# A change to a kernel

A Trainium2 kernel in Tile. Each change is traced through the code before it is run; then its result is given, and at the end why.

## The inputs

From the reference program:

~~~python
D_MODEL = 1024
BATCH = 1
SEQ = 512
DEPTH = 2
N_MIXERS = 2
N_HGRN_LAYERS = (DEPTH + 1) // 2
N_DSA_LAYERS = DEPTH // 2
HGRN_EXPAND = 128
HGRN_HEADS = D_MODEL // HGRN_EXPAND
HGRN_DK = HGRN_EXPAND
HGRN_DV = D_MODEL // HGRN_HEADS
HGRN_CHUNK = 32
ATT_HEADS = 16
ATT_HEAD_DIM = D_MODEL // ATT_HEADS
ATT_KV_HEADS = 2
ATT_GROUP = ATT_HEADS // ATT_KV_HEADS
IDX_HEADS = 8
IDX_HEAD_DIM = 64
TOPK_MAX = 256
Q_BLOCK = 128
DSA_SPLITS = (ATT_HEADS * ATT_HEAD_DIM, ATT_KV_HEADS * ATT_HEAD_DIM, ATT_KV_HEADS * ATT_HEAD_DIM,
              IDX_HEADS * IDX_HEAD_DIM, IDX_HEAD_DIM, IDX_HEADS)
DSA_IN_WIDTH = sum(DSA_SPLITS)
REL_BUCKETS = 32
REL_MAX_DIST = 128
D_FF = 2816
CONV_WIDTH = 3
EPS = 1e-6
NEG_BIG = -1e30
TINY = 1e-30
N_MIXERS_2 = 3
GRID_W = 64
N_HEADS = 16
HEAD_DIM = D_MODEL // N_HEADS
N_KV_HEADS = 4
ROPE_THETA = 10000.0
HY_ORDER = 2
HY_EMB_DIM = 33
HY_FILTER_WIDTH = 64
HY_FAST_DECAY = 0.3
HY_SLOW_DECAY = 1.5
HY_TARGET = 1e-2
S5_GROUP = 16
def setup_inputs(seed=0):
    out = dict(first_inputs(seed))
    for name, value in second_inputs(seed + 1).items():
        if name != "x":
            out[name + "_2"] = value
    return out
def setup_inputs(seed=0):
    import zlib
    import numpy as np
    out = dict(_drawn_inputs(seed))
    spreads = {}
    factors = {'rel_bias': 4.501,
     'ffn_conv_b': 3.834,
     'norm1_g_2': 4.652,
     'norm2_g_2': 6.547,
     'final_g_2': 2.957,
     'attn_q_gain_2': 8.0,
     'attn_k_gain_2': 8.0,
     'hy_conv_b_2': 4.749,
     'hy_f_b1_2': 4.105,
     'hy_f_b2_2': 3.017,
     'hy_f_freq_2': 8.0,
     'ffn_conv_b_2': 8.0}
    for name, (base, spread) in spreads.items():
        noise = np.random.default_rng([zlib.crc32(name.encode()), seed]).standard_normal(out[name].shape)
        drawn = base * np.exp(spread * noise) if base else spread * noise
        out[name] = __import__('jax').numpy.asarray(drawn.astype(out[name].dtype))
    for name, factor in factors.items():
        out[name] = (out[name] * factor).astype(out[name].dtype)
    return out
~~~

## The kernel

This version passes the check below. Parts that the changes do not touch are left out, as marked.

~~~python
from contextlib import ExitStack
import numpy as np
import concourse.bass as bass
from concourse import mybir
F32 = mybir.dt.float32
F32R = mybir.dt.float32r
BF16 = mybir.dt.bfloat16
I32 = mybir.dt.int32
AF = mybir.ActivationFunctionType
ALU = mybir.AluOpType
AX = mybir.AxisListType
PSUM = bass.MemoryType.PSUM
T = 512
D = 1024
KC = D // 128
# ... lines 16 to 20 left out
def _col(v):
    return np.ascontiguousarray(np.asarray(v).reshape(-1, 128).T)
def _tiles(w, width=128, depth=8):
    rows, cols = w.shape
    out = []
    for c in range(0, cols, width):
        for k in range(0, rows, depth * 128):
            b = w[k : k + depth * 128, c : c + width]
            b = b.reshape(-1, 128, b.shape[1]).transpose(1, 0, 2)
            out.append(b.reshape(-1))
    return np.concatenate(out)
def _level_masks():
    s = np.arange(128)[:, None]
    out = []
    for lv in (1, 2, 4, 8, 16, 32):
        t = np.arange(128).reshape(-1, 2, lv)[:, 1].reshape(1, -1)
        out.append(np.tile((t // lv == s // lv + 1)[:, None], (1, 4, 1)))
    return np.stack(out, 1).astype(np.int32)
def _bias_picks():
    n = np.maximum(255 - np.arange(384), 0)
    far = 16 + (np.log(np.maximum(n, 16).astype(np.float32) / np.float32(16)) / np.float32(np.log(8.0)) * 16).astype(np.int32)
    bucket = np.where(n < 16, n, np.minimum(far, 31))
    out = np.zeros((32, 384), np.float32)
    out[31] = 1.0
    out[bucket, np.arange(384)] -= 1.0
    return out
def _rope():
    inv = np.float32(1.0) / np.float32(10000.0) ** (np.arange(16, dtype=np.float32) / np.float32(16))
    row = np.repeat(np.arange(T // 64, dtype=np.float32), 64)[None] * inv[:, None]
    col = np.tile(np.arange(64, dtype=np.float32), T // 64)[None] * inv[:, None]
    ang = np.concatenate([row, col], 0).astype(np.float32).astype(np.float64)
    both = np.stack([np.cos(ang), np.sin(ang)], 1).astype(np.float32)
    return np.ascontiguousarray(np.tile(both, (4, 1, 1)))
def _parity(m):
    return np.ascontiguousarray(m.reshape(2, 128, 2, -1).transpose(1, 2, 0, 3))
# ... lines 56 to 66 stand in the diff
    w = f32(2.0 * np.pi) * np.arange(T, dtype=f32) / f32(T)
    ang = (w[:, None] * np.linspace(1e-4, 15, 16).astype(f32)[None]).astype(np.float64)
    z = np.concatenate([t, np.cos(ang), -np.sin(ang)], 1).astype(f32)
    deltas = np.abs(np.linspace(np.log(1e-2) / 1.5, np.log(1e-2) / 0.3, D)).astype(f32)
    decay = np.exp((-t * deltas[None]).astype(np.float64)).astype(f32)
    zt = _parity(z).transpose(3, 1, 2, 0).reshape(33, T)
    dec = _parity(decay).reshape(128, 4, 2, 512).transpose(2, 1, 0, 3)
    return np.ascontiguousarray(zt), np.ascontiguousarray(dec)
def _pack(inp):
    g = {k: np.asarray(v) for k, v in inp.items()}
    a = {}
    a["xT"] = np.ascontiguousarray(g["x"][0].T)
    a["ident"] = np.eye(128, dtype=np.float32)
    a["masks"] = _level_masks()
    w = g["hgrn_w_in"][0].reshape(D, 4, 4, 256)
    a["w_hg"] = np.concatenate([_tiles(w[:, j, grp]) for grp in range(4) for j in (1, 0, 2, 3)])
    a["w_hgo"] = _tiles(g["hgrn_w_out"][0])
    a["norms"] = np.concatenate(
        [_col(g[n][i]) for i in range(2) for n in ("attn_norm", "ffn_norm")]
# ... lines 86 to 88 left out
    a["hg_cols"] = np.concatenate([_col(g["hgrn_lower_bounds"][0]), _col(g["hgrn_gate_norm"][0])], 1)
    for layer in range(2):
        up = g["ffn_w_up"][layer]
        a[f"w_up{layer}"] = np.concatenate(
# ... lines 93 to 95 left out
        a[f"w_dn{layer}"] = np.concatenate([_tiles(dn[a * 128 : b * 128]) for a, b in PARTS])
        a[f"ff_cols{layer}"] = np.concatenate(
# ... lines 98 to 101 left out
    a["w_dsa"] = np.concatenate([_tiles(w[:, 1280:1792]), _tiles(w[:, 1024:1280]), _tiles(w[:, :1024])])
# ... lines 103 to 105 left out
    up = np.triu(np.ones((128, 128), np.float32), 1)
    a["future"] = np.concatenate([up * np.float32(-1e30), up * np.float32(1e30)], 1)
    for layer in range(2):
        up = g["ffn_w_up_2"][layer]
        a[f"w_up{layer}_2"] = np.concatenate(
# ... lines 111 to 113 left out
        a[f"w_dn{layer}_2"] = np.concatenate([_tiles(dn[a * 128 : b * 128]) for a, b in PARTS])
        a[f"ff_cols{layer}_2"] = np.concatenate(
            [_col(g["ffn_conv_w_2"][layer][i]) for i in range(3)] + [_col(g["ffn_conv_b_2"][layer])], 1
        )
        a[f"ada_cols{layer}"] = np.concatenate(
            [_col(g["norm1_g_2"][layer]), _col(g["norm2_g_2"][layer]), _col(g["ada_b_2"][layer])], 1
        )
        a[f"ada_w{layer}"] = np.ascontiguousarray(g["ada_w_2"][layer])
    w = g["attn_w_qkv_2"][0]
    eo = lambda m: m.reshape(D, -1, 4, 32, 2).transpose(0, 1, 4, 2, 3).reshape(D, -1)
    a["w_at"] = np.concatenate([_tiles(eo(w[:, 1024:1280])), _tiles(w[:, 1280:]), _tiles(eo(w[:, :1024]))])
    a["w_ato"] = _tiles(g["attn_w_o_2"][0])
    gains = [np.tile(g[f"attn_{n}_gain_2"][0][o::2], 4) for n in "qk" for o in (0, 1)]
    a["at_cols"] = np.ascontiguousarray(np.stack(gains, 1))
    a["rope"] = _rope()
    a["sel4"] = np.kron(np.eye(4, dtype=np.float32), np.full((32, 1), 1 / 64, np.float32))
    a["w_hy"] = _tiles(g["hy_w_in_2"][0])
    a["w_hyo"] = _tiles(g["hy_w_out_2"][0])
    a["hy_cols"] = np.concatenate(
        [_col(g["hy_conv_w_2"][0][i]) for i in range(3)] + [_col(g["hy_conv_b_2"][0])], 1
    )
    two = lambda v: np.concatenate([v, v], -1)
    a["hy_w1"] = g["hy_f_w1_2"][0]
    a["hy_w2"] = two(g["hy_f_w2_2"][0])
    a["hy_mlp"] = np.stack([two(g[f"hy_f_{n}_2"][0]) for n in ("b1", "b2", "freq")], 1)
    w3 = g["hy_f_w3_2"][0].reshape(64, 2, 2, 2, 512).transpose(1, 3, 2, 0, 4)
    a["hy_w3"] = np.concatenate([w3, w3], 3)
    a["hy_skip"] = g["hy_skip_2"][0].reshape(2, 2, 1, 512)
    a["waves"], a["waves_inv"] = _waves()
    a["hy_z"], a["hy_decay"] = _positions()
    return a
class _Core:
    def __init__(self, tc, A, es):
        self.tc, self.nc, self.A = tc, tc.nc, A
        nc = self.nc
        P = lambda name, bufs, **k: es.enter_context(tc.tile_pool(name=name, bufs=bufs, reuse_waits="tile", **k))
        self.const = P("const", 1)
        self.xp = P("xres", 1)
        self.raw = P("wraw", 4)
        self.wh = P("wh", 3)
        self.wl = P("wl", 3)
        self.hp = P("acts", 1)
        self.sm = P("small", 2)
        self.s1 = P("small1", 1)
        self.ps = P("ps", 4, space=PSUM)
        self.px = P("px", 4, space=PSUM)
        self.x = self.xp.tile([128, KC, T], F32, name="x", tag="x")
        xv = A["xT"].rearrange("(c p) t -> p c t", p=128)
        for c in range(KC):
            nc.sync.dma_start(self.x[:, c], xv[:, c])
        self.ident = self.const.tile([128, 128], F32, name="ident")
        nc.gpsimd.dma_start(self.ident, A["ident"])
        self.ones = self.const.tile([128, 1], F32, name="ones")
        nc.vector.memset(self.ones, 1.0 / D)
        self.one = self.const.tile([128, 1], F32, name="one")
# ... lines 169 to 173 left out
        self.filtered = False
        self.spec = P("spec", 1, space=bass.MemoryType.DRAM).tile([2, 2, 2, 128, 2, 2, 512], F32, name="spec")
        self.mods = {}
        self.mhalf = self.const.tile([128, 16], F32, name="mhalf")
        nc.vector.memset(self.mhalf, -0.5)
    def cols(self, name, pool=None):
        ap = self.A[name]
        t = (pool or self.const).tile(list(ap.shape), F32, name=name)
        self.nc.gpsimd.dma_start(t, ap)
        return t
    def tick(self):
        if self.gens:
            try:
                next(self.gens[0])
            except StopIteration:
                self.gens.pop(0)
    def drain(self):
        while self.gens:
# ... lines 192 to 208 stand in the diff
        nc.tensor.matmul(ps, hi[:, s], xh, start=first, stop=False)
        nc.tensor.matmul(ps, lo[:, s], xh, start=False, stop=False)
        nc.tensor.matmul(ps, hi[:, s], xl, start=False, stop=last)
    def block(self, act, nk=KC, width=128):
        w = self.weight(nk * width)
        ps = self.ps.tile([128, T], F32, name="ps")
        xh, xl = act
        for k in range(nk):
            s = slice(k * width, k * width + width)
            self.mm3(ps[:width], w, s, xh[:, k], xl[:, k], k == 0, k == nk - 1)
        return ps
    def split(self, hi, lo, src):
        self.nc.scalar.activation(hi, src, AF.Copy)
        self.nc.vector.tensor_tensor(lo, src, hi.bitcast(F32), op=ALU.subtract)
    def square(self, c):
        nc = self.nc
        if c == 0:
            self.acc = self.s1.tile([128, T], F32, name="acc")
            nc.scalar.activation(self.acc, self.x[:, 0], AF.Square)
            return
        sq = self.sm.tile([128, T], F32, name="sq")
        nc.scalar.activation(sq, self.x[:, c], AF.Square)
        if c < KC - 1:
            nc.vector.tensor_tensor(self.acc, self.acc, sq, op=ALU.add)
        else:
            self.sq = sq
    def mean(self, sq):
        p = self.px.tile([128, 4], F32, name="px")
        for t in range(4):
            self.nc.tensor.matmul(p[:, t : t + 1], sq[:, t * 128 : t * 128 + 128], self.ones, start=True, stop=True)
        return p
    def means(self, most, last):
        nc = self.nc
        m = self.sm.tile([128, 4], F32, name="most")
        nc.vector.tensor_scalar(m, self.mean(most), EPS, None, op0=ALU.add)
        v = self.sm.tile([128, 4], F32, name="msq")
        nc.vector.tensor_tensor(v, self.mean(last), m, op=ALU.add)
        return v
    def rsqrt(self, v):
        r = self.sm.tile([128, 4], F32, name="rstd", bufs=4)
        self.nc.gpsimd.tensor_tensor(r, v, self.mhalf[:, :4], op=ALU.pow)
        return r
    def rstd(self):
        return self.rsqrt(self.means(self.acc, self.sq))
    def wide(self, r):
        p = self.px.tile([128, T], F32, name="px")
        for t in range(4):
            self.nc.tensor.matmul(
                p[:, t * 128 : t * 128 + 128], r[:, t : t + 1].broadcast_to([128, 128]), self.ident, start=True, stop=True
# ... lines 258 to 264 left out
        return self.hp.tile([128, KC, T], F32R, name="xh"), self.hp.tile([128, KC, T], F32R, name="xl")
    def gained(self, act, c, gain):
        nc = self.nc
        xh, xl = act
        nc.scalar.activation(xh[:, c], self.x[:, c], AF.Copy, scale=gain)
        nc.vector.scalar_tensor_tensor(xl[:, c], self.x[:, c], gain, xh[:, c].bitcast(F32), op0=ALU.mult, op1=ALU.subtract)
# ... lines 271 to 278 left out
    def begin2(self, gain, shift, R):
        nc = self.nc
        act = xh, xl = self.acts()
        for c in range(KC):
            h = self.sm.tile([128, T], F32, name="hn")
# ... lines 284 to 286 left out
            nc.vector.tensor_tensor(xl[:, c], h, xh[:, c].bitcast(F32), op=ALU.subtract)
# ... lines 288 to 293 left out
def _ada(k, layer):
    nc, A = k.nc, k.A
# ... lines 296 to 298 left out
    w = A[f"ada_w{layer}"].rearrange("(c p) n -> p c n", p=128)
    ca = k.const.tile([128, KC], F32, name="ca")
    nc.scalar.activation(ca, k.gains[6], AF.Silu)
    with k.tc.tile_pool(name="ada", bufs=2, reuse_waits="tile") as pool:
        for i in range(6):
            acc = pool.tile([128, D], F32, name="adacc")
            for c in range(KC):
                raw = pool.tile([128, D], F32, name="adraw")
                nc.gpsimd.dma_start(raw, w[:, c, i * D : i * D + D])
                if c == 0:
                    nc.vector.tensor_scalar(acc, raw, ca[:, 0:1], None, op0=ALU.mult)
                else:
                    nc.vector.scalar_tensor_tensor(acc, raw, ca[:, c : c + 1], acc, op0=ALU.mult, op1=ALU.add)
                yield
            p = k.px.tile([128, KC], F32, name="px")
# ... lines 314 to 323 left out
            yield
def _hgrn(k):
    nc, tc, x = k.nc, k.tc, k.x
    cols = k.cols("hg_cols")
    with ExitStack() as es:
        P = lambda name, bufs, **kw: es.enter_context(tc.tile_pool(name=name, bufs=bufs, reuse_waits="tile", **kw))
        one = P("hg1", 1)
        b2 = P("hg2", 2)
        b3 = P("hg3", 4)
        masks = one.tile([128, 6, 4, 64], I32, name="masks")
        nc.gpsimd.dma_start(masks, k.A["masks"])
        identi = k.ident.bitcast(I32)[:, None, :].broadcast_to([128, 4, 128])
        lb = one.tile([128, KC], F32, name="lb")
        oml = one.tile([128, KC], F32, name="oml")
        raw = cols[:, 0:8]
        nc.vector.tensor_tensor(lb, raw, raw, op=ALU.subtract)
# ... lines 340 to 343 left out
        nc.vector.tensor_tensor(lb, ex, ex, op=ALU.subtract)
# ... lines 345 to 351 left out
        k.stream("w_hg")
        for grp in range(4):
            H = []
            for b in range(2):
# ... lines 356 to 363 left out
                nc.scalar.activation(kk, kk, AF.Copy, scale=oml[:, h : h + 1])
# ... lines 365 to 367 left out
                H.append(s)
            for b, s in enumerate(H):
# ... lines 370 to 375 left out
            def scores(s, m, lv):
                p = k.px.tile([128, 4, 64 if lv else 128], F32, name="px")
                for c in range(4):
                    cc = slice(c * 128, c * 128 + 128)
# ... lines 380 to 393 left out
            lv = 1
# ... lines 395 to 402 left out
                        p = k.px.tile([64, 4, 64], F32, name="px")
# ... lines 404 to 409 left out
                        p = k.px.tile([128, 256], F32, name="px")
# ... lines 411 to 417 left out
                        p = k.px.tile([128, 2, 256], F32, name="px")
# ... lines 419 to 440 left out
                p = k.px.tile([128, 4, 128], F32, name="px")
# ... lines 442 to 473 left out
                on = b2.tile([128, 4, 128], F32, name="on")
                for t in range(4):
                    nc.scalar.activation(on[:, t], s["o"][:, t], AF.Copy, scale=ro[:, b * 4 + t : b * 4 + t + 1])
                p = k.px.tile([128, T], F32, name="px")
# ... lines 478 to 488 left out
def _dsa_bias(k, pool):
    nc, A = k.nc, k.A
    near = pool.tile([128, 17, 256], F32, name="near")
    nc.gpsimd.memset(near[:, 0], 0.0)
    with ExitStack() as es:
        P = lambda name, bufs, **kw: es.enter_context(k.tc.tile_pool(name=name, bufs=bufs, **kw))
# ... lines 495 to 499 left out
        p = k.px.tile([16, 384], F32, name="px")
# ... lines 501 to 509 left out
def _dsa(k):
    nc, tc, x = k.nc, k.tc, k.x
    with ExitStack() as es:
        P = lambda name, bufs, **kw: es.enter_context(tc.tile_pool(name=name, bufs=bufs, reuse_waits="tile", **kw))
        one = P("ds1", 1)
        qp = P("dsq", 17)
        b2 = P("ds2", 2)
# ... lines 517 to 523 left out
        def parts(ps, n, scale=1.0):
            f = b4.tile([128, T], F32, name="f")
            nc.vector.scalar_tensor_tensor(f[:n], ps[:n], scale, R[:n], op0=ALU.mult, op1=ALU.mult)
            hi = one.tile([128, T], F32R, name="fh")
            lo = one.tile([128, T], F32R, name="fl")
# ... lines 529 to 549 left out
        f, hi, lo = parts(k.block(act, width=72), 72)
        ki = doubled(hi, lo, 0)
        p = k.px.tile([128, 4, 72], F32, name="px")
# ... lines 553 to 565 left out
                p = k.px.tile([128, T], F32, name="px")
# ... lines 567 to 588 left out
        f, hi, lo = parts(k.block(act), 128)
        kd = [doubled(hi, lo, 0), doubled(hi, lo, 64)]
        vT = b4.tile([128, T], F32, name="f")
        ps = k.block(act)
        nc.vector.tensor_tensor(vT, ps, R, op=ALU.mult)
        p = k.px.tile([128, 4, 128], F32, name="px")
# ... lines 595 to 606 left out
        for tt in range(4):
            w = (tt + 1) * 128
            nw = min(w, 256)
            for half in range(2):
                po = k.ps.tile([128, 4, 128], F32, name="ps")
# ... lines 612 to 617 left out
                        p = k.px.tile([128, T], F32, name="px")
# ... lines 619 to 646 left out
                        p = k.ps.tile([128, T], F32, name="ps")
# ... lines 648 to 664 left out
                p = k.px.tile([128, 4, 128], F32, name="px")
# ... lines 666 to 676 left out
                tk = slice(tt * 128, tt * 128 + 128)
# ... lines 678 to 685 left out
def _ffn_causal(k, layer):
    nc, tc, x = k.nc, k.tc, k.x
    with ExitStack() as es:
        P = lambda name, bufs, **kw: es.enter_context(tc.tile_pool(name=name, bufs=bufs, reuse_waits="tile", **kw))
        wk = P("ffw", 2)
        one = P("ff1", 1)
        cw = k.cols(f"ff_cols{layer}", one).rearrange("p (i j) -> p i j", i=4)
        act, r, R = k.begin(k.gains[2 * layer + 1])
        def conv(ps, j, nm):
            h = wk.tile([128, T + 2], F32, name="h" + nm)
            nc.gpsimd.memset(h[:, 0:2], 0.0)
            nc.vector.tensor_tensor(h[:, 2:], ps, R, op=ALU.mult)
            t = wk.tile([128, T], F32, name="t" + nm)
            nc.scalar.activation(t, h[:, 2:], AF.Identity, scale=cw[:, 2, j : j + 1], bias=cw[:, 3, j : j + 1])
            nc.vector.scalar_tensor_tensor(t, h[:, 1 : T + 1], cw[:, 1, j : j + 1], t, op0=ALU.mult, op1=ALU.add)
            nc.vector.scalar_tensor_tensor(t, h[:, 0:T], cw[:, 0, j : j + 1], t, op0=ALU.mult, op1=ALU.add)
            return t
        up, dn = 0, 0
        for j0, j1 in PARTS:
            ah = one.tile([128, 8, T], F32R, name="ah")
            al = one.tile([128, 8, T], F32R, name="al")
# ... lines 707 to 726 left out
def _between(k):
    with k.tc.tile_pool(name="btw", bufs=1, reuse_waits="tile") as pool:
        _between_norms(k, pool)
def _between_norms(k, pool):
# ... lines 731 to 734 left out
    for c in range(KC):
        for i, scale in enumerate((1.0, fn[:, c : c + 1])):
            last = c == KC - 1
            if c == 0 or last:
                sq = pool.tile([128, T], F32, name=f"sq{i}{c}")
                parts[i].append(sq)
            else:
                sq = k.sm.tile([128, T], F32, name="sq")
# ... lines 743 to 761 left out
def _attention(k):
# ... lines 763 to 767 left out
    with ExitStack() as es:
        P = lambda name, bufs, **kw: es.enter_context(tc.tile_pool(name=name, bufs=bufs, reuse_waits="tile", **kw))
        one = P("at1", 1)
        qp = P("atq", 16)
        b2 = P("at2", 2)
# ... lines 773 to 775 left out
        nc.gpsimd.dma_start(rope, k.A["rope"])
        cos, sin = rope[:, 0], rope[:, 1]
        def rotated(ge, go, scale):
            pe, po = k.block(act), k.block(act)
            ms = k.px.tile([128, 4, 4], F32, name="px")
            e, o = (b2.tile([128, T], F32, name=n) for n in ("ev", "od"))
            sq = []
            for m, p in ((e, pe), (o, po)):
                nc.scalar.activation(m, p, AF.Copy)
                q = b2.tile([128, T], F32, name="t1")
                nc.scalar.activation(q, m, AF.Square)
                sq.append(q)
            for t in range(4):
                for i in range(2):
                    nc.tensor.matmul(ms[:, t], sq[i][:, t * 128 : t * 128 + 128], sel, start=i == 0, stop=i == 1)
# ... lines 791 to 796 left out
            p = k.px.tile([128, T], F32, name="px")
            for t in range(4):
                nc.tensor.matmul(p[:, t * 128 : t * 128 + 128], rx[:, t], k.ident, start=True, stop=True)
            nc.vector.scalar_tensor_tensor(e, e, ge, p, op0=ALU.mult, op1=ALU.mult)
            nc.vector.scalar_tensor_tensor(o, o, go, p, op0=ALU.mult, op1=ALU.mult)
            out = b2.tile([128, 4, T], F32R, name="qs", bufs=1)
            for i, (c0, c1, op) in enumerate(((cos, sin, ALU.subtract), (sin, cos, ALU.add))):
                a = b2.tile([128, T], F32, name="t1")
                b = b2.tile([128, T], F32, name="t2", bufs=3)
# ... lines 806 to 808 left out
                k.split(out[:, i], out[:, 2 + i], a)
            return out
        def place(d, i, src):
            eng = nc.gpsimd if i == 3 else nc.sync
            eng.dma_start(d[i * 32 : i * 32 + 32].bitcast(F32), src.bitcast(F32))
        k.stream("w_at")
        ks = rotated(gc[:, 2:3], gc[:, 3:4], 1.0)
        kd = []
        for kv in range(4):
            pair = []
            for z in range(2):
# ... lines 820 to 822 left out
                pair.append(d)
            kd.append(pair)
        v = one.tile([128, 4, 4, 192], F32, name="v")
        nc.gpsimd.memset(v, 0.0)
        for j in range(2):
            ps = k.block(act)
            vT = b2.tile([128, T], F32, name="t1")
            nc.scalar.activation(vT, ps, AF.Copy)
            p = k.px.tile([128, 4, 128], F32, name="px")
            for c in range(4):
                nc.tensor.transpose(p[:, c], vT[:, c * 128 : c * 128 + 128], k.ident)
            for z in range(2):
                nc.scalar.activation(v[:, 2 * j + z, :, 64:128], p[:, :, z * 64 : z * 64 + 64], AF.Copy)
        q = []
        for j in range(4):
            qs = rotated(gc[:, 0:1], gc[:, 1:2], 0.125)
            for z in range(4):
# ... lines 840 to 842 left out
                q.append(d)
        oh, ol = k.acts()
        for pr in range(8):
            kv = pr // 2
            po = k.ps.tile([128, T], F32, name="ps")
            den = b2.tile([128, 4, 2], F32, name="den")
            for t in range(4):
                for e in range(2):
                    h = 2 * pr + e
                    p = k.px.tile([128, T], F32, name="px")
# ... lines 853 to 855 left out
                    mx = b2.tile([128, 1], F32, name="mx", bufs=4)
                    nc.vector.tensor_reduce(mx, p, axis=AX.X, op=ALU.max, negate=True)
                    pb = b2.tile([128, T], F32, name="pb", bufs=3)
                    nc.scalar.activation(pb, p, AF.Exp, bias=mx, accum_out=den[:, t, e : e + 1])
                    p = k.ps.tile([128, T], F32, name="ps")
                    for c in range(4):
                        nc.tensor.transpose(p[:, c * 128 : c * 128 + 128], pb[:, c * 128 : c * 128 + 128], k.ident)
                    pt = b2.tile([128, T], F32, name="pt", tag="t2", bufs=3)
                    if e:
                        nc.vector.tensor_copy(pt, p)
                    else:
                        nc.scalar.activation(pt, p, AF.Copy)
# ... lines 868 to 880 left out
            p = k.px.tile([128, T], F32, name="px")
            for t in range(4):
                nc.tensor.matmul(p[:, t * 128 : t * 128 + 128], rx[:, t], k.ident, start=True, stop=True)
            rw = one.tile([128, T], F32, name="rw")
            nc.scalar.activation(rw, p, AF.Copy)
            nc.vector.tensor_tensor(rw, po, rw, op=ALU.mult)
            k.split(oh[:, pr], ol[:, pr], rw)
        k.stream("w_ato")
# ... lines 889 to 891 left out
def _ffn_gated(k, layer):
    nc, tc, x = k.nc, k.tc, k.x
    mod = k.mods[layer]
    with ExitStack() as es:
        P = lambda name, bufs, **kw: es.enter_context(tc.tile_pool(name=name, bufs=bufs, reuse_waits="tile", **kw))
        wk = P("fgw", 2)
        one = P("fg1", 1)
# ... lines 899 to 901 left out
        for j0, j1 in PARTS:
            ah = one.tile([128, 8, T], F32R, name="ah")
            al = one.tile([128, 8, T], F32R, name="al")
            k.stream(f"w_up{layer}_2")
            k.woff = up
            for j in range(j0, j1):
# ... lines 908 to 920 left out
                k.split(ah[:, jj], al[:, jj], t)
# ... lines 922 to 924 left out
            k.stream(f"w_dn{layer}_2")
            k.woff = dn
            for c in range(KC):
                ps = k.block((ah, al), nk=j1 - j0)
                nc.vector.scalar_tensor_tensor(x[:, c], ps, mod[:, 40 + c : 41 + c], x[:, c], op0=ALU.mult, op1=ALU.add)
                k.tick()
            dn = k.woff
        k.drain()
def _filters(k):
    nc, A = k.nc, k.A
    with ExitStack() as es:
        P = lambda name, bufs, **kw: es.enter_context(k.tc.tile_pool(name=name, bufs=bufs, reuse_waits="tile", **kw))
        one = P("hf1", 1)
        b2 = P("hf2", 2)
        z = b2.tile([33, T], F32, name="z", tag="u")
        nc.gpsimd.dma_start(z, A["hy_z"])
        w1 = one.tile([33, 64], F32, name="w1")
        nc.gpsimd.dma_start(w1, A["hy_w1"])
        w2 = one.tile([64, 128], F32, name="w2")
        nc.gpsimd.dma_start(w2, A["hy_w2"])
# ... lines 945 to 951 stand in the diff
            t = b2.tile([128, T], F32, name="t")
            big = 1.5 * 2.0**23
            nc.vector.tensor_scalar(t[:n], u[:n], float(np.float32(0.5 / np.pi)), big, op0=ALU.mult, op1=ALU.add)
            nc.vector.tensor_scalar(t[:n], t[:n], big, None, op0=ALU.subtract)
            p0 = 6.28125
            p1 = float(np.float32(np.round((2 * np.pi - p0) * 2.0**22) * 2.0**-22))
            p2 = float(np.float32(2 * np.pi - p0 - p1))
            for p in (p0, p1, p2):
                nc.vector.scalar_tensor_tensor(u[:n], t[:n], -p, u[:n], op0=ALU.mult, op1=ALU.add)
            pi = float(np.nextafter(np.float32(np.pi), np.float32(0)))
            nc.vector.tensor_scalar(u[:n], u[:n], pi, -pi, op0=ALU.min, op1=ALU.max)
            a = b2.tile([128, T], F32, name="t")
            nc.scalar.activation(a[:n], u[:n], AF.Sin)
            return a
        p = k.px.tile([128, T], F32, name="px")
        nc.tensor.matmul(p[:64], w1, z, start=True, stop=True)
        a1 = sine(p, 64, 0)
        yield
        p = k.px.tile([128, T], F32, name="px")
# ... lines 971 to 973 left out
        nc.scalar.activation(st, a2, AF.Copy)
        nc.vector.tensor_tensor(st[64:], a2[64:], st[64:].bitcast(F32), op=ALU.subtract)
        yield
        for o in range(2):
            for half in range(2):
                w3 = []
                for d in range(2):
                    raw = b2.tile([128, 512], F32, name="w3r", tag="t")
                    nc.gpsimd.dma_start(raw, A["hy_w3"][o, half, d])
                    hi, lo = (one.tile([128, 512], F32R, name=f"w3{n}{d}") for n in "hl")
                    k.split(hi, lo, raw)
                    w3.append((hi, lo))
                fb = [one.tile([128, 4, 512], F32, name=n) for n in "fb"]
                acc = one.tile([128, 512], F32, name="l1")
                for c in range(4):
                    dec = b2.tile([128, 512], F32, name="dec", tag="u")
                    nc.gpsimd.dma_start(dec, A["hy_decay"][half, c])
                    for d in range(2):
                        p = k.px.tile([128, 512], F32, name="px")
# ... lines 993 to 1005 left out
                    yield
                f, b = fb
                p = k.px.tile([128, 4], F32, name="px")
# ... lines 1009 to 1012 left out
                p = k.px.tile([128, T], F32, name="px")
                for t in range(4):
                    nc.tensor.matmul(
                        p[:, t * 128 : t * 128 + 128], rc[:, t : t + 1].broadcast_to([128, 128]), k.ident, start=True, stop=True
                    )
                inv = one.tile([128, 1, 512], F32, name="inv")
                nc.scalar.activation(inv[:, 0], p, AF.Copy)
                skip = b2.tile([1, 512], F32, name="skip")
                nc.gpsimd.dma_start(skip, A["hy_skip"][o, half])
                for c in range(4):
                    nc.vector.tensor_tensor(f[:, c], f[:, c], b[:, c], op=ALU.add)
                    nc.vector.scalar_tensor_tensor(b[:, c], b[:, c], -2.0, f[:, c], op0=ALU.mult, op1=ALU.add)
                    for d in range(2):
                        nc.vector.tensor_tensor(fb[d][:, c], fb[d][:, c], inv[:, 0], op=ALU.mult)
                    if c == 0:
                        nc.vector.tensor_tensor(f[0:1, 0], f[0:1, 0], skip, op=ALU.add)
                    yield
                for kt in range(2):
                    for i in range(2):
                        ps = []
                        for par in range(2):
                            p = k.px.tile([128, 512], F32, name="px")
                            for c in range(2):
                                nc.tensor.matmul(
                                    p, waves[:, i, par, c, kt * 128 : kt * 128 + 128], fb[i][:, 2 * par + c], start=c == 0, stop=c == 1
                                )
                            ps.append(p)
                        ev = one.tile([128, 512], F32, name="ev")
                        nc.scalar.activation(ev, ps[0], AF.Copy)
                        out = b2.tile([128, 2, 512], F32, name="sp")
                        nc.vector.tensor_tensor(out[:, 0], ps[1], ev, op=ALU.add)
                        a, bb = (ps[1], ev) if i else (ev, ps[1])
                        nc.vector.tensor_tensor(out[:, 1], a, bb, op=ALU.subtract)
                        nc.gpsimd.dma_start(k.spec[o, half, kt, :, i], out)
                        yield
def _hyena(k):
    nc, tc, A = k.nc, k.tc, k.A
    mod = k.mods[1]
    with ExitStack() as es:
        P = lambda name, bufs, **kw: es.enter_context(tc.tile_pool(name=name, bufs=bufs, reuse_waits="tile", **kw))
        one = P("hy1", 1)
# ... lines 1054 to 1158 stand in the diff
        for c in range(KC):
            ps = k.block((oh, ol))
            nc.vector.scalar_tensor_tensor(x[:, c], ps, mod[:, 16 + c : 17 + c], x[:, c], op0=ALU.mult, op1=ALU.add)
def _finish(k):
    nc = k.nc
    with k.tc.tile_pool(name="fin", bufs=1, reuse_waits="tile") as pool:
        y = pool.tile([128, 2, 4, 512], F32, name="y")
        for h in range(2):
            ps = [k.ps.tile([128, T], F32, name="ps") for t in range(4)]
            for c in range(4 * h, 4 * h + 4):
                xg = pool.tile([128, T], F32, name="xg", bufs=2)
                nc.scalar.activation(xg, k.x[:, c], AF.Copy, scale=k.gains[5][:, c : c + 1])
                k.square(c)
                for t in range(4):
                    o = c % 4 * 128
                    nc.tensor.transpose(ps[t][:, o : o + 128], xg[:, t * 128 : t * 128 + 128], k.ident)
            if h == 0:
                for t in range(4):
                    nc.vector.tensor_copy(y[:, 0, t], ps[t])
        r = k.rstd()
        ov = k.A["out"].rearrange("(t p) (h f) -> h t p f", p=128, h=2)
        for t in range(4):
# ... lines 1181 to 1184 left out
            else:
                nc.scalar.activation(y[:, 1, t], ps[t], AF.Copy, scale=r[:, t : t + 1])
            nc.sync.dma_start(ov[1, t], y[:, 1, t])
def _build(tc, A, first=0, last=10):
    nc = tc.nc
    with ExitStack() as es:
        k = _Core(tc, A, es)
# ... lines 1192 to 1203 left out
        for i in range(first, last):
            if i in (1, 3):
                k.gens.append(_ada(k, i // 2))
            if i == 6 or i >= 7 and not k.filtered:
                k.gens.append(_filters(k))
                k.filtered = True
            if i >= 4:
                for layer in range(2):
                    if layer not in k.mods:
                        k.gens.append(_ada(k, layer))
# ... lines 1214 to 1217 left out
        if last < 10:
            for c in range(KC):
                ov = A["out"].rearrange("(t p) (c f) -> c p t f", p=128, f=128)
                p = k.px.tile([128, 4, 128], F32, name="px")
                for t in range(4):
                    nc.tensor.transpose(p[:, t], k.x[:, c, t * 128 : t * 128 + 128], k.ident)
                y = k.sm.tile([128, 4, 128], F32, name="hn")
                nc.vector.tensor_copy(y, p)
                nc.sync.dma_start(ov[c], y)
def kernel(**inputs):
# ... lines 1228 to 1232 left out
    A = {n: nc.dram_tensor(n, a.shape, mybir.dt.from_np(a.dtype), kind="ExternalInput").ap() for n, a in arrays.items()}
    A["out"] = nc.dram_tensor("out", (T, D), F32, kind="ExternalOutput").ap()
    with _tile.TileContext(nc, schedule_with_timeline_sim=True) as tc:
        _build(tc, A)
    r = _run(nc, [arrays], core_ids=[0])
    return r.results[0]["out"][None]
~~~

## The check

Each version is built for the chip and then run in the instruction-level simulator with its race detector on. The run must end, and the outputs must be finite and agree with the reference within bounds. A version can fail by a data race, a semaphore race, a deadlock, NaN or inf, wrong values, a read of memory that it has not written, or a refusal by the build. The simulator fills memory that was never written with NaN and refuses most reads of bytes that still belong to an earlier tile. Tile gives a tile its slot at its first write; tiles of one tag take their slots in the order in which the code first writes them, while other ready work may be reordered; a deadlock over slots is found when the kernel is built. The race detector takes semaphore waits and drains, with what follows from them, as order. Queue order serves between TensorE's matmuls and transposes, except in the row-tile case below; on another engine it does not order a compute instruction's write after an earlier compute instruction's read, whatever the distance. It also counts as data races, when nothing orders them, two engines on one PSUM bank and 32-partition quadrant, reads included; two matmuls from different row tiles of one tiling mode into one bank and quadrant; and two Pool instructions in which different Q7 cores both read or both write the same 16 partitions, the cores being counted from each operand's start partition. A wait on an engine's compute instruction covers its earlier compute instructions. Most reads of SBUF or PSUM bytes last written under another tensor's name are refused, padding included.

## Change 1, to the kernel above

~~~diff
--- before.py
+++ after.py
@@ -56,11 +56,10 @@
 def _waves():
     lk = np.arange(T)[:, None] * (2 * np.arange(T // 2)[None] + 1) % 2048
     ang = lk * (np.pi / 1024)
-    fwd = np.stack([_parity(f(ang).astype(np.float32)) for f in (np.cos, np.sin)], 1)
-    inv = np.stack(
-        [f(ang).astype(np.float32).reshape(T // 2, 2, T // 2).transpose(2, 1, 0).reshape(2, 128, 2, T // 2) for f in (np.cos, np.sin)], 0
-    )
-    return fwd.reshape(128, -1), np.ascontiguousarray(inv.transpose(2, 0, 3, 1, 4)).reshape(128, -1)
+    both = [f(ang).astype(np.float32) for f in (np.cos, np.sin)]
+    fwd = np.concatenate([_parity(m).reshape(-1) for m in both])
+    inv = np.stack([m[::2].T.reshape(2, 128, T // 2).transpose(1, 0, 2) for m in both], 1)
+    return fwd, np.ascontiguousarray(inv).reshape(-1)
 def _positions():
     f32 = np.float32
     t = np.linspace(0.0, 1.0, T).astype(f32)[:, None]
@@ -192,17 +191,19 @@
             self.tick()
     def stream(self, name):
         self.wsrc, self.woff = self.A[name], 0
-    def weight(self, n=1024):
+    def weight(self, n=1024, into=None):
         nc = self.nc
-        raw = self.raw.tile([128, 1024], F32, name="raw")
+        raw = self.raw.tile([128, 1024], F32, name="raw")[:, :n]
         src = self.wsrc[self.woff : self.woff + 128 * n].rearrange("(p n) -> p n", p=128)
-        nc.sync.dma_start(raw[:, :n], src)
+        nc.sync.dma_start(raw, src)
         self.woff += 128 * n
-        hi = self.wh.tile([128, 1024], F32R, name="hi")
-        nc.scalar.activation(hi[:, :n], raw[:, :n], AF.Copy)
-        lo = self.wl.tile([128, 1024], F32R, name="lo")
-        nc.vector.tensor_tensor(lo[:, :n], raw[:, :n], hi[:, :n].bitcast(F32), op=ALU.subtract)
-        return hi, lo
+        if into is None:
+            into = [
+                self.wh.tile([128, 1024], F32R, name="hi")[:, :n],
+                self.wl.tile([128, 1024], F32R, name="lo")[:, :n],
+            ]
+        self.split(*into, raw)
+        return into
     def mm3(self, ps, w, s, xh, xl, first, last):
         nc = self.nc
         hi, lo = w
@@ -945,7 +946,8 @@
         mlp = one.tile([128, 3], F32, name="mlp")
         nc.gpsimd.dma_start(mlp, A["hy_mlp"])
         waves = one.tile([128, 2, 2, 2, 256], F32, name="waves")
-        nc.gpsimd.dma_start(waves, A["waves"].rearrange("p (f r c k) -> p f r c k", f=2, r=2, c=2))
+        for f in range(2):
+            nc.gpsimd.dma_start(waves[:, f], A["waves"].rearrange("(f p r c k) -> f p r c k", f=2, p=128, r=2, c=2)[f])
         def sine(ps, n, b):
             u = b2.tile([128, T], F32, name="u")
             nc.vector.tensor_scalar(u[:n], ps[:n], mlp[:n, b : b + 1], mlp[:n, 2:3], op0=ALU.add, op1=ALU.mult)
@@ -1054,105 +1056,110 @@
         b2 = P("hy2", 2)
         dr = P("hyd", 1, space=bass.MemoryType.DRAM)
         cols = k.cols("hy_cols", one)
-        fwd = one.tile([128, 2, 2, 2, 256], F32, name="fwd")
-        nc.gpsimd.dma_start(fwd, A["waves"].rearrange("p (f r c k) -> p f r c k", f=2, r=2, c=2))
-        inv = one.tile([128, 2, 2, 2, 256], F32, name="inv")
-        nc.gpsimd.dma_start(inv, A["waves_inv"].rearrange("p (f r c k) -> p f r c k", f=2, r=2, c=2))
+        waves = [one.tile([128, 2, 2, 2, 256], F32R, name=f"fw{n}") for n in "hl"]
+        back = [one.tile([128, 2, 2, 256], F32R, name=f"bw{n}") for n in "hl"]
+        k.stream("waves")
+        for f in range(2):
+            k.weight(into=[w[:, f].rearrange("p r c k -> p (r c k)") for w in waves])
+        k.stream("waves_inv")
+        k.weight(into=[w.rearrange("p f c k -> p (f c k)") for w in back])
         act = k.modulated(mod, 0)
         kept = dr.tile([128, KC, T], F32, name="kept")
         nc.gpsimd.dma_start(kept, k.x)
-        z = k.xp.tile([128, 4, D], F32, name="z", tag="x")
-        gates = [one.tile([128, 4, D], F32, name=f"x{i}") for i in range(2)]
+        zh = k.xp.tile([128, 4, D], F32R, name="zh", tag="x")
+        zl = one.tile([128, 4, D], F32R, name="zl")
         k.stream("w_hy")
-        def project(j, dst):
-            c = j % 8
+        def project(j):
             ps = k.block(act)
             w = [cols[:, 24 * i + j : 24 * i + j + 1] for i in range(4)]
-            t = b2.tile([128, T], F32, name="t")
+            t = k.sm.tile([128, T], F32, name="t", tag="hn")
             nc.scalar.activation(t, ps, AF.Identity, scale=w[1], bias=w[3])
             nc.vector.scalar_tensor_tensor(t[:, 1:], ps[:, : T - 1], w[0], t[:, 1:], op0=ALU.mult, op1=ALU.add)
             nc.vector.scalar_tensor_tensor(t[:, : T - 1], ps[:, 1:], w[2], t[:, : T - 1], op0=ALU.mult, op1=ALU.add)
-            p = k.px.tile([128, 4, 128], F32, name="px")
+            p = k.ps.tile([128, 4, 128], F32, name="ps")
             tv = t.rearrange("p (c j two) -> p two c j", two=2, j=128)
             for q in range(4):
                 nc.tensor.transpose(p[:, q], tv[:, q // 2, q % 2], k.ident)
-            nc.scalar.activation(dst[:, :, c * 128 : c * 128 + 128], p, AF.Copy)
+            return p
+        def product(p, w, s, y, first, last):
+            nc.tensor.matmul(p, w[0][s], y[0], start=first, stop=False)
+            nc.tensor.matmul(p, w[1][s], y[0], start=False, stop=False)
+            nc.tensor.matmul(p, w[0][s], y[1], start=False, stop=last)
         def conv(o, half):
             ch = slice(half * 512, half * 512 + 512)
-            ab = []
+            al = slice(None)
+            out = [k.px.tile([128, 512], F32, name="px") for q in range(4)]
             for kt in range(2):
-                sp = b2.tile([128, 2, 2, 512], F32, name="sp")
-                nc.gpsimd.dma_start(sp, k.spec[o, half, kt])
-                xs = []
+                kc = slice(kt * 128, kt * 128 + 128)
+                xs, sp = [], []
                 for i in range(2):
+                    s = b2.tile([128, 2, 512], F32, name="sp", bufs=3)
+                    nc.gpsimd.dma_start(s, k.spec[o, half, kt, :, i])
+                    sp.append(s)
                     ps = []
                     for par in range(2):
-                        p = k.px.tile([128, 512], F32, name="px")
+                        p = k.ps.tile([128, 512], F32, name="ps")
                         for c in range(2):
-                            nc.tensor.matmul(
-                                p, fwd[:, i, par, c, kt * 128 : kt * 128 + 128], z[:, 2 * par + c, ch], start=c == 0, stop=c == 1
-                            )
+                            z = [m[:, 2 * par + c, ch] for m in (zh, zl)]
+                            product(p, waves, (al, i, par, c, kc), z, c == 0, c == 1)
                         ps.append(p)
-                    ev = one.tile([128, 512], F32, name=f"ev{i}")
+                    ev = k.sm.tile([128, 512], F32, name="ev", tag="sq")
                     nc.scalar.activation(ev, ps[0], AF.Copy)
-                    out = one.tile([128, 2, 512], F32, name=f"xs{i}")
-                    nc.vector.tensor_tensor(out[:, 0], ps[1], ev, op=ALU.add)
+                    x = one.tile([128, 2, 512], F32, name=f"xs{i}")
+                    nc.vector.tensor_tensor(x[:, 0], ps[1], ev, op=ALU.add)
                     a, b = (ps[1], ev) if i else (ev, ps[1])
-                    nc.vector.tensor_tensor(out[:, 1], a, b, op=ALU.subtract)
-                    xs.append(out)
-                fc, fs = sp[:, 0], sp[:, 1]
-                t1 = one.tile([128, 2, 512], F32, name="p1")
-                y = b2.tile([128, 2, 2, 512], F32, name="y")
-                nc.vector.tensor_tensor(y[:, 0], xs[0], fc, op=ALU.mult)
-                nc.vector.tensor_tensor(y[:, 1], xs[1], fs, op=ALU.mult)
-                nc.vector.tensor_tensor(t1, y[:, 0], y[:, 1], op=ALU.subtract)
-                nc.vector.tensor_tensor(xs[0], xs[0], fs, op=ALU.mult)
+                    nc.vector.tensor_tensor(x[:, 1], a, b, op=ALU.subtract)
+                    xs.append(x)
+                fc, fs = sp
+                re = one.tile([128, 2, 512], F32, name="re")
+                im = one.tile([128, 2, 512], F32, name="im")
+                nc.vector.tensor_tensor(re, xs[0], fc, op=ALU.mult)
+                nc.vector.tensor_tensor(im, xs[1], fs, op=ALU.mult)
+                nc.vector.tensor_tensor(re, re, im, op=ALU.subtract)
+                nc.vector.tensor_tensor(im, xs[0], fs, op=ALU.mult)
                 nc.vector.tensor_tensor(xs[1], xs[1], fc, op=ALU.mult)
-                nc.vector.tensor_tensor(xs[0], xs[0], xs[1], op=ALU.add)
-                nc.vector.tensor_tensor(y[:, 0, 0], t1[:, 0], t1[:, 1], op=ALU.add)
-                nc.vector.tensor_tensor(y[:, 0, 1], xs[0][:, 0], xs[0][:, 1], op=ALU.subtract)
-                nc.vector.tensor_tensor(y[:, 1, 0], t1[:, 0], t1[:, 1], op=ALU.subtract)
-                nc.vector.tensor_tensor(y[:, 1, 1], xs[0][:, 0], xs[0][:, 1], op=ALU.add)
-                ab.append(y)
-            for q in range(4):
-                par, c = q // 2, q % 2
-                p = k.ps.tile([128, 512], F32, name="ps")
-                for kt in range(2):
+                nc.vector.tensor_tensor(im, im, xs[1], op=ALU.add)
+                yh, yl = (b2.tile([128, 2, 2, 512], F32R, name=f"y{n}", bufs=1) for n in "hl")
+                for par in range(2):
+                    for i, m in enumerate((re, im)):
+                        t = k.sm.tile([128, 512], F32, name="y", tag="sq")
+                        nc.vector.tensor_tensor(t, m[:, 0], m[:, 1], op=ALU.add if par == i else ALU.subtract)
+                        k.split(yh[:, par, i], yl[:, par, i], t)
+                for q in range(4):
+                    par, c = q // 2, q % 2
+                    tk = slice(c * 128, c * 128 + 128)
                     for i in range(2):
-                        nc.tensor.matmul(
-                            p,
-                            inv[:, i, par, kt, c * 128 : c * 128 + 128],
-                            ab[kt][:, par, i],
-                            start=kt == 0 and i == 0,
-                            stop=kt == 1 and i == 1,
-                        )
-                yield q, p
+                        w, s = (waves, (al, i, 1, kt, tk)) if par else (back, (al, i, kt, tk))
+                        y = [m[:, par, i] for m in (yh, yl)]
+                        product(out[q], w, s, y, kt == 0 and i == 0, kt == 1 and i == 1)
+            return out
         for j in range(8):
-            project(j, z)
+            c = slice(j * 128, j * 128 + 128)
+            k.split(zh[:, :, c], zl[:, :, c], project(j))
         for o in range(2):
             for half in range(2):
                 ch = slice(half * 512, half * 512 + 512)
+                g = b2.tile([128, 4, 512], F32, name="g")
                 for j in range(4):
-                    project(8 + 8 * o + 4 * half + j, gates[o])
-                if o == 0:
-                    for q, p in conv(o, half):
-                        nc.vector.scalar_tensor_tensor(z[:, q, ch], p, 1.0 / 512, gates[0][:, q, ch], op0=ALU.mult, op1=ALU.mult)
-                else:
+                    p = project(8 + 8 * o + 4 * half + j)
+                    nc.scalar.activation(g[:, :, j * 128 : j * 128 + 128], p, AF.Copy)
+                out = conv(o, half)
+                for q in range(4):
+                    nc.vector.scalar_tensor_tensor(g[:, q], out[q], 1.0 / 512, g[:, q], op0=ALU.mult, op1=ALU.mult)
+                    if o == 0:
+                        k.split(zh[:, q, ch], zl[:, q, ch], g[:, q])
+                if o == 1:
                     if half == 0:
                         oh, ol = k.acts()
-                    g = gates[1]
-                    for q, p in conv(o, half):
-                        nc.vector.scalar_tensor_tensor(g[:, q, ch], p, 1.0 / 512, g[:, q, ch], op0=ALU.mult, op1=ALU.mult)
                     for j in range(4):
                         cb = half * 4 + j
-                        p = k.px.tile([128, 4, 128], F32, name="px")
+                        p = k.ps.tile([128, 4, 128], F32, name="ps")
                         for q in range(4):
-                            nc.tensor.transpose(p[:, q], g[:, q, cb * 128 : cb * 128 + 128], k.ident)
+                            nc.tensor.transpose(p[:, q], g[:, q, j * 128 : j * 128 + 128], k.ident)
                         pv = p.rearrange("p (two c) j -> p two c j", two=2)
                         hv, lv = (m[:, cb].rearrange("p (c j two) -> p two c j", two=2, j=128) for m in (oh, ol))
                         for par in range(2):
-                            nc.scalar.activation(hv[:, par], pv[:, par], AF.Copy)
-                            nc.vector.tensor_tensor(lv[:, par], pv[:, par], hv[:, par].bitcast(F32), op=ALU.subtract)
+                            k.split(hv[:, par], lv[:, par], pv[:, par])
         x = k.x = k.xp.tile([128, KC, T], F32, name="x", tag="x")
         nc.gpsimd.dma_start(x, kept)
         k.stream("w_hyo")
~~~

### Trace

**Step 1. The diff in order.**
- `_waves`: `fwd` becomes a flat 1-D array, one 128×1024 block per function. `inv` keeps only even rows, laid out `[p, f, kt, j]`, also flat.
- `weight`: the tiles are sliced to `n`, an `into` argument appears, and the split goes through `split`.
- `_filters`: `waves` is loaded by two DMAs from the flat array.
- `_hyena` tables: `fwh`, `fwl`, `bwh`, `bwl` are F32R. `zh` takes tag "x", `zl` is in `hy1`.
- `project`: its scratch moves to `k.sm` tag "hn". Its transposes move from tag "px" to tag "ps". It now returns the PSUM tile.
- `conv`: four `px` tiles are accumulators over `kt`, and spectra go to "ps". `ev` and `y` use tag "sq"; `sp` is resized, and `yh`, `yl`, `re`, `im` are new.
- Main loop: gates become `g` (2 bufs). The output transposes move from "px" to "ps", then are split into `oh`, `ol`.

**Step 2. Are the wave tables right?**
`_parity` of [512, 256] gives `[p, r, c, k]` with row l = 256c + 2p + r. One function is 128·4·256 = 131072 values, which is what one `weight()` call with n=1024 consumes. The second call starts at offset 131072, the sine block. For the inverse, `m[::2].T` is [k, j]; reshaped and transposed it is `[p, kt, j]`, stacked to `[p, f, kt, j]` of 1024 columns. This matches `back[..., i, kt, tk]`.

For par = 1 the code uses `waves` at `(al, i, 1, kt, tk)`. That entry has l = 2(128kt + p) + 1 = 2k + 1 and column j, so its phase is (2k+1)(2j+1). The inverse wants row 2j+1 at column k, which is the same product. The tables hold the right values.

**Step 3. `weight` and legality.**
`into` is a pair of APs of 1024 columns and `split(*into, raw)` writes F32R by ScalarE, then by VectorE. `block` slices stay below n = nk·width. `product` uses F32R for both operands. `k.split(zh[:, :, c], zl[:, :, c], project(j))` has shapes [128, 4, 128] throughout, and its VectorE instruction has one PSUM input and one SBUF input, within the one-PSUM-input rule of the Trainium skill's PSUM page. The filter DMA selects `[f]` of a 5-D view, giving `p r c k`. Nothing here is refused.

**Step 4. Space.**
Old `hy1`: 8+8+32+4+8+4 = 64 KiB; old `hy2`: 2·(2+8+8) = 36 KiB, together 100. New `hy1`: 16+8+16+8+8 = 56; new `hy2`: 3·4 + 8+8 + 2·8 = 44, together 100. "hn" and "sq" already exist in `small` at [128, 512]. Growth is nil.

**Step 5. Does `zh` get its slot?**
Tag "x" has one buffer. Readers of the old `x` are `modulated` and the `kept` DMA, both coded earlier and independent of `zh`. The slot frees.

**Step 6. PSUM inside `conv`.**
`out` takes all four "px" slots, first written at kt = 0 for q = 0..3. Spectra use two "ps" tiles per i, read by `ev` and the VectorE adds, then released. Nothing else in `conv` asks for "px". At kt = 1 accumulation continues with `start` false. Each group has its own bank, so no `start` clears another group's bits. After the four `scalar_tensor_tensor` reads, the `px` slots free. `conv` alone can proceed.

**Step 7. Can `oh`, `ol` get their slots at o = 1, half = 0?**
`acts` ends in `self.hp.tile(..., name="xh"), self.hp.tile(..., name="xl")` and `self.hp = P("acts", 1)`. So `oh` shares one slot with the `xh` of `act`, given that `k.modulated(mod, 0)` builds its pair through `acts`, as the printed `begin2` does (`modulated`'s own lines are left out). `act` is still needed: at o = 1, half = 1 the code calls `project(8 + 8 + 4 + j)` for j = 0..3, each running `k.block(act)`. The first write to `oh` must therefore wait for those four blocks of half 1. The scheduler must hoist the half-1 blocks ahead of the half-0 output splits.

**Step 8. Did the earlier version allow that hoist?**
There the output transposes T0..T3 of half 0 sat in "px", filling its four slots until `oh` could be written. The half-1 blocks B0..B3 sat in "ps", which was otherwise empty once `conv`'s tiles were multiplied into `g`. B0 and B1 could be read into the two "t" buffers, B2 and B3 could stay in "ps". All four matmul groups ended, `act` was released, `oh` got its slot, T0..T3 drained. The arrangement relied on the two tags being separate.

**Step 9. The same walk in the new code.**
Tag "ps", four slots, first-write order around the boundary: spectra of conv(1, 0), then T0, T1, T2, T3 from
`p = k.ps.tile([128, 4, 128], F32, name="ps")` in the output loop, then B0 (`block`), P0 (`project` transposes), B1, P1, and so on.

- Spectra: all released once `xs` is built.
- T0..T3: transposes of `g`, which is ready. They take the four slots.
- T0's release needs `k.split(hv[:, par], lv[:, par], pv[:, par])` to have run. That writes `oh[:, 0]` and `ol[:, 0]`, which need the slots of `act`.
- `act`'s release needs the matmuls of B0, B1, B2, B3.
- B0 needs a "ps" slot, and it comes after T3 in tag order. All four are held by T0..T3.

So T0 waits for `act`, `act` waits for B0, and B0 waits for T0.

**Step 10. Is there an escape?**
Could B0 be first written before T0? One tag's tiles are first written in code order, and T0..T3 precede B0 in the code. Could T's reader avoid `oh`? Both halves of the split write into `oh` or `ol`, with no staging copy. Could any T use another slot? "px" is idle at this point, but the tag is fixed. Could `g` block first instead? It has two buffers and does not matter. The cycle closes on any schedule.

**Step 11. Remaining places.**
`sp` with three buffers rotates over two per kt, with DMA writes waiting on its readers. "sq" with two buffers serves `ev` and `y` in sequence, each consumed promptly. `yh`, `yl` with one buffer wait at kt = 1 for the kt = 0 matmuls into `out`, which can finish. At o = 0 the `zh[:, q, ch]` overwrite touches only its own half's columns and is ordered after `conv`'s matmuls, which `out` depends on. No second fault appears.

**Step 12. Weighing.**
Arithmetic, space and operand rules hold. The fault is a slot cycle between tag "ps" (four slots) and `acts` (one slot) at o = 1, half 0 to half 1. It does not depend on timing and is met while the kernel is being built, before any run. The remaining uncertainty is the unprinted body of `modulated`. The forecast is a deadlock.

Verdict before the run: it deadlocks (chance of passing: 6 in 100).

### Result

The version deadlocked.

~~~text
DeadlockException: Deadlock detected!
Tile x_18130 (needed by I-18131, InstDMACopy from kernel.py::1164) is waiting for a slot of tag 'x' (without tag= or offset=, a tile's tag is its name) of pool 'xres' (bufs=1); all of that tag's slots are held by zh_16274.
Tile hi_17863 (needed by I-17865, InstActivation from kernel.py::222) is waiting for a slot of tag 'hi' (without tag= or offset=, a tile's tag is its name) of pool 'wh' (bufs=3); all of that tag's slots are held by hi_17740, hi_17781, hi_17822.
Tile raw_18228 (needed by I-18229, InstDMACopy from kernel.py::198) is waiting for a slot of tag 'raw' (without tag= or offset=, a tile's tag is its name) of pool 'wraw' (bufs=4); all of that tag's slots are held by raw_17861, raw_18132, raw_18164, raw_18196.
Tile sp_18019 (needed by I-18020, InstDMACopy from kernel.py::1097) is waiting for a slot of tag 'sp' (without tag= or offset=, a tile's tag is its name) of pool 'hy2' (bufs=3); all of that tag's slots are held by sp_17906, sp_17927, sp_17998.
Tile xh_17699 (needed by I-17706, InstActivation from kernel.py::222) is waiting for a slot of tag 'xh' (without tag= or offset=, a tile's tag is its name) of pool 'acts' (bufs=1); all of that tag's slots are held by xh_16230.
Tile ps_17744 (needed by I-17745, InstMatmult from kernel.py::210) is waiting for a slot of tag 'ps' (without tag= or offset=, a tile's tag is its name) of pool 'ps' (bufs=4); all of that tag's slots are held by ps_17701, ps_17710, ps_17719, ps_17728.
If the tiles on a line above must be live at the same time, raise bufs= for their tag or give some of them another tag.
  line 1242, in kernel: with _tile.TileContext(nc, schedule_with_timeline_sim=True) as tc:
~~~

## Trying a fix

Step 9 found it. `ps_17744` is B0 of half 1, refused because `ps_17701`, `ps_17710`, `ps_17719` and `ps_17728` are T0..T3. These wait for `xh_17699`, the new `oh`, whose slot `xh_16230` of `act` holds. The output transposes need a tag that B0..B3 do not use.

~~~diff
--- before.py
+++ after.py
@@ -1154,5 +1154,5 @@
                     for j in range(4):
                         cb = half * 4 + j
-                        p = k.ps.tile([128, 4, 128], F32, name="ps")
+                        p = k.px.tile([128, 4, 128], F32, name="px")
                         for q in range(4):
                             nc.tensor.transpose(p[:, q], g[:, q, j * 128 : j * 128 + 128], k.ident)
~~~

T0..T3 take the four "px" slots once `out` has been multiplied into `g`. B0..B3 and their transposes rotate through "ps" and drain into the second buffer of `g`, so `act` is released and `oh` gets its slot. The next `out` tiles follow T0..T3 in "px", which then drain. PSUM and SBUF totals stay as they were. The remaining risk is a numerical or race fault in the new transforms that the deadlock hid; the tables and signs recount correctly. Chance of passing: 88 in 100.

The patched version passed the check.

The run confirms that the deadlock is gone and that no second fault that the check can find was hidden behind it; the patched version was not run on a chip. The patch cures the fault for the check. It takes back one line of the change, the move of the output transposes to "ps", and keeps the rest. The `out` tiles of the last `conv` still have to wait for slots of "px" until T0..T3 drain into `oh` and `ol`. No other printed place needs the mend.

## Why change 1 failed

A tile waits while all of its tag's slots are held, as the message states, and tiles of one tag are first written in code order, which is Tile's stated behaviour. Before the change the output transposes stood in "px". Waiting there for `oh`, they left "ps" to the half-1 blocks, so `act` could be read to its end and released.

On a chip. The build stops while the instructions are being ordered, so no program exists and nothing reaches a chip.

The trace in hindsight. The forecast was right. Steps 7 to 10 decided it, and the message and the passing run bear them out.

The space sums recount to 100 KiB before and after, and the table block to 131072 values. Step 8 is right that the old "px" tag kept the half-1 blocks free to use "ps". The patched version restores that separation for the output transposes alone, and it passed.

Step 7 rested on the left-out body of `modulated`. The message settles it: xh_16230 held the only slot.

To carry over. When a change moves tiles onto a tag that later blocks also use, check whether the readers that release them write a tile whose slot is held by one that those later blocks must still read. If so, and the moved tiles fill every slot of the tag before the blocks, as four transposes did here, the first-write order closes a cycle.
